# Two two-layer hybrid mixer stacks with FFNs over 272 tokens

A Trainium2 kernel in Tile, and a series of changes to it. Each change is traced through the code, then its result is given.

The kernel runs two mixer1/ffn1 layers on 272 tokens, then two mixer2/ffn2 layers on the last 256, with the residual kept in SBUF as `XR`. `Stream` loads weights in the order that `weight_plan` lists, two chunks per raw block, and splits each chunk into a high and a low F32R tile; `lin` multiplies them in three TensorE passes into the four `lin` PSUM banks, or into `mx` banks where `mx=True`, and an `evac` callback empties each bank. Branch computations are Python generators in `Background`, advanced by `bg.step` after each output feature and completed by `bg.need`. Activations live in tags with a fixed number of slots, such as `t4` with 20 in the first stage and `t1`. Tile draws the semaphores from the recorded accesses and hands out a tag's slots in the order of first writes.

## The inputs

The reference program's inputs, by name, type and shape:

~~~text
x: float32 [1, 256, 1024]
meta: float32 [16, 1024]
norm_mix_g: float32 [2, 1024]
w_in: float32 [2, 1024, 13312]
w_branch: float32 [2, 3, 1024, 1024]
w_out: float32 [2, 1024, 1024]
hg_lb: float32 [2, 1024]
da_lambda: float32 [2, 4, 64]
da_subln_g: float32 [2, 128]
norm_ffn_g: float32 [2, 1024]
w_ffn_in: float32 [2, 1024, 5632]
ffn_conv_w: float32 [2, 3, 5632]
ffn_conv_b: float32 [2, 5632]
w_ffn_out: float32 [2, 2816, 1024]
norm_final_g: float32 [1024]
positions_2: int32 [1, 256]
attn_norm_g_2: float32 [2, 1024]
w_in_2: float32 [2, 1024, 6744]
mla_q_norm_g_2: float32 [2, 256]
mla_w_q_up_2: float32 [2, 256, 384]
mla_kv_norm_g_2: float32 [2, 128]
mla_w_kv_up_2: float32 [2, 128, 512]
conv_w_2: float32 [2, 3, 256]
gla_w_gate_up_2: float32 [2, 16, 128]
gla_b_gate_2: float32 [2, 128]
gla_norm_g_2: float32 [2, 64]
w_branch_2: float32 [2, 4, 256, 1024]
w_out_2: float32 [2, 1024, 1024]
ffn_norm_g_2: float32 [2, 1024]
w_ffn_gate_2: float32 [2, 1024, 2816]
w_ffn_up_2: float32 [2, 1024, 2816]
w_ffn_down_2: float32 [2, 2816, 1024]
final_norm_g_2: float32 [1024]
~~~

## The kernel

This version passes the check below. Parts that the changes do not touch are left out, as marked.

~~~python
import math
from collections import deque
from contextlib import ExitStack
import numpy as np
import concourse.bass as bass
import concourse.tile as tile
from concourse import mybir
from concourse._compat import with_exitstack
F32 = mybir.dt.float32
F32R = mybir.dt.float32r
BF16 = mybir.dt.bfloat16
U8 = mybir.dt.uint8
I32 = mybir.dt.int32
AF = mybir.ActivationFunctionType
ALU = mybir.AluOpType
AX = mybir.AxisListType
P = 128
D = 1024
KD = D // P
SEQ = 256
NM = 16
NT = NM + SEQ
DEPTH = 2
DFF = 2816
KF = DFF // P
EPS = 1e-6
NEG = -1e30
LB_FLOOR = 1e-30
THETA = 10000.0
BR1 = (1, 2, 0)
BR2 = (1, 0, 3, 2)
HP = 0
HPS = 0
HPE = 200
RAWB = 3
AHEAD = 3
HLB = 5
LNEXP = "natural_log_exp_and_others"
IN2 = {}
_o = 0
for _n, _w in (("cq", 256), ("ckv", 128), ("krope", 32), ("cb", 256), ("cc", 256), ("cx", 256),
               ("dq", 256), ("dk", 64), ("dv", 64), ("iq", 256), ("ik", 32), ("iw", 8),
               ("gq", 128), ("gk", 128), ("gv", 256), ("glr", 16), ("gr", 256), ("gate", 4096)):
    IN2[_n] = _o
    _o += _w
LEVELS = (64, 32, 16, 8, 4, 2, 1)
def shape_constants():
    f = np.float32
    t = np.arange(NT, dtype=f)
    def angles(d):
        inv = (f(THETA) ** (-np.arange(0, d, 2, dtype=f) / f(d))).astype(f)
        return (t[:, None] * inv[None, :]).astype(f)
# ... lines 53 to 89 left out
VECS = (("nmix", "norm_mix_g"), ("nffn", "norm_ffn_g"), ("nfin", "norm_final_g"), ("lb", "hg_lb"),
        ("sub", "da_subln_g"), ("amix", "attn_norm_g_2"), ("affn", "ffn_norm_g_2"), ("afin", "final_norm_g_2"),
        ("mq", "mla_q_norm_g_2"), ("mkv", "mla_kv_norm_g_2"), ("cw", "conv_w_2"), ("gb", "gla_b_gate_2"))
VCOL = {}
# ... lines 94 to 98 left out
NVEC = _o
CHUNK = 1024
BLOCK = 2 * CHUNK
def weight_plan():
    units, chunks = {}, []
    def unit(key, kind, w, nk, cols):
        nf = sum(c[1] for c in cols)
        step = max(1, CHUNK // nf)
        for k0 in range(0, nk, step):
            n = min(step, nk - k0)
            chunks.append((n, nf, [(c[2] if len(c) > 2 else w, k0, n, c[0], c[1]) for c in cols]))
        units.setdefault(key, []).append((kind, nk, nf, -(-nk // step)))
    def feats(key, w, nk, c0, nf, first_k=False):
        c = c0
        while c < c0 + nf:
            wd = 512 if first_k and c == c0 and nf >= 512 else 256
            unit(key, "k" if wd == 512 else "f", w, nk, [(c, wd)])
            c += wd
    for li in range(DEPTH):
        w = ("w_in", li)
        o = dict(rq=0, rk=512, rv=1024, rg=2048, hq=3072, hf=4096, hi=5120, hg=6144, dq=7168, dk=8192, dv=9216, mg=10240)
        for g in range(2):
            for i, nm in enumerate(("hf", "hq", "hi", "hg")):
                feats((li, nm, g), w, KD, o[nm] + 512 * g, 512, first_k=(g == 0 and i == 0))
        for g in range(2):
            for nm in ("dk", "dq", "dv"):
                feats((li, nm, g), w, KD, o[nm] + 512 * g, 512)
        for nm in ("rk", "rq"):
            feats((li, nm, 0), w, KD, o[nm], 512)
        for g in range(2):
            for nm in ("rv", "rg"):
                feats((li, nm, g), w, KD, o[nm] + 512 * g, 512)
        for br in BR1:
            feats((li, "mg", br), w, KD, o["mg"] + 1024 * br, 1024)
            feats((li, "wb", br), ("w_branch", li, br), KD, 0, 1024)
        for i in range(2):
            unit((li, "wo", i), "k", ("w_out", li), KD, [(512 * i, 512)])
        for j in range(KF // 2):
            wf = ("w_ffn_in", li)
            if j == 0:
                unit((li, "fi", j), "k", wf, KD, [(0, 256), (DFF, 256)])
            else:
                unit((li, "fi", j), "f", wf, KD, [(256 * j, 256)])
                unit((li, "fi", j), "f", wf, KD, [(DFF + 256 * j, 256)])
        for i in range(2):
            unit((li, "fo", i), "k", ("w_ffn_out", li), KF, [(512 * i, 512)])
    for li in range(DEPTH):
        w = ("w_in_2", li)
        o = IN2
        unit((li, "2a"), "k", w, KD, [(o["iq"], 256), (o["cq"], 256)])
        unit((li, "2misc"), "f", w, KD, [(o["krope"], 32), (o["krope"] + 16, 16), (o["krope"], 16), (o["ik"], 40), (o["glr"], 24)])
        unit((li, "2b"), "f", w, KD, [(o["ckv"], 128), (o["dk"], 128)])
        unit((li, "2dq"), "f", w, KD, [(o["dq"], 256)])
        unit((li, "2gqk"), "f", w, KD, [(o["gq"], 256)])
        unit((li, "2gv"), "f", w, KD, [(o["gv"], 256)])
        unit((li, "2gr"), "f", w, KD, [(o["gr"], 256)])
        unit((li, "2qup"), "f", ("mla_w_q_up_2", li), 2,
             [(96 * h, 64) for h in range(4)] + [(96 * h + 64, 32) for h in range(4)]
# ... lines 157 to 159 left out
        for nm in ("cc", "cx", "cb"):
            unit((li, "2" + nm), "f", w, KD, [(o[nm], 256)])
        for i, br in enumerate(BR2):
            for b in BR2[i + (i > 0):i + 2]:
                feats((li, "2gate", b), w, KD, o["gate"] + 1024 * b, 1024)
            for c in (0, 512):
                unit((li, "2wb", br), "f", ("w_branch_2", li, br), 2, [(c, 512)])
        for i in range(2):
            unit((li, "2wo", i), "k", ("w_out_2", li), KD, [(512 * i, 512)])
# ... lines 169 to 178 left out
def lay_out(x):
    f = np.float32
    _, chunks = weight_plan()
    ws = np.zeros((-(-len(chunks) // 2), P, BLOCK), f)
# ... lines 183 to 196 left out
class Stream:
    def __init__(self, tc, src, chunks, raw_pool, hl_pool, raw_bufs, ahead):
        self.tc, self.nc = tc, tc.nc
        self.src, self.chunks = src, chunks
        self.raw_pool, self.hl_pool = raw_pool, hl_pool
        self.raw_bufs, self.ahead = raw_bufs, ahead
        self.raws, self.parts = {}, {}
        self.small = 4
        self.n_dma = self.n_split = self.n_get = 0
    def _dma(self):
# ... lines 207 to 209 left out
        raw = self.raw_pool.tile([P, BLOCK], F32, name="wraw", tag="wraw")
# ... lines 211 to 219 left out
    def _split(self):
# ... lines 221 to 227 left out
        h = self.hl_pool.tile([P, nk, nf], F32R, name="wh", tag="wh")
        l = self.hl_pool.tile([P, nk, nf], F32R, name="wl", tag="wl")
# ... lines 230 to 235 left out
    def get(self):
        i = self.n_get
        while self.n_split <= min(i + self.ahead, len(self.chunks) - 1):
            self._split()
        self.n_get += 1
        return self.parts.pop(i)
class Background:
    def __init__(self):
        self.lanes = [deque(), deque(), deque()]
        self.turn = 0
        self.credit = 0.0
    def add(self, g, lane=0, key=None):
        self.lanes[lane].append((key, g))
    def _one(self, lane):
        q = self.lanes[lane]
        while q:
            try:
                next(q[0][1])
                return True
            except StopIteration:
                q.popleft()
        return False
# ... lines 258 to 267 left out
    def need(self, *keys):
        def left():
            return [l for l, q in enumerate(self.lanes) if any(k in keys for k, _ in q)]
        while left():
            for l in left():
                self._one(l)
@with_exitstack
def kernel_body(ctx: ExitStack, tc: tile.TileContext, a: dict):
    nc = tc.nc
    V, S, T, G = nc.vector, nc.scalar, nc.tensor, nc.gpsimd
    PSUM = bass.MemoryType.PSUM
    const = ctx.enter_context(tc.tile_pool(name="const", bufs=1))
    rawp = ctx.enter_context(tc.tile_pool(name="rawp", bufs=RAWB))
    hlp = ctx.enter_context(tc.tile_pool(name="hlp", bufs=HLB))
    ps_lin = ctx.enter_context(tc.tile_pool(name="ps_lin", bufs=4, space=PSUM))
    ps_mx = ctx.enter_context(tc.tile_pool(name="ps_mx", bufs=4, space=PSUM))
    pools = {"n4": 20, "n1": 7}
    def t4(name, dt=F32, shape=(P, 4, NT)):
        return pools["act"].tile(list(shape), dt, name=name, tag="t4", bufs=pools["n4"])
    def x4(name, dt=F32, shape=(P, 4, NT)):
        return const.tile(list(shape), dt, name=name, tag="x4", bufs=4)
    def t1(name, dt=F32, shape=(P, 512)):
        return pools["act"].tile(list(shape), dt, name=name, tag="t1", bufs=pools["n1"])
    def sm(name, shape, dt=F32):
        return pools["act"].tile(list(shape), dt, name=name, tag="sm", bufs=24)
    def one(name, shape, dt=F32):
        return pools["act"].tile(list(shape), dt, name=name, tag=name, bufs=1)
    def psm(name, shape):
        return ps_mx.tile(list(shape), F32, name=name, tag="mx")
    tt, ts, stt = V.tensor_tensor, V.tensor_scalar, V.scalar_tensor_tensor
    b1 = ExitStack()
    pools["act"] = b1.enter_context(tc.tile_pool(name="act1", bufs=1))
    xv = const.tile([P, NVEC + KD * NT], F32, name="xv")
    vec, XR = xv[:, 0:NVEC], xv[:, NVEC:].rearrange("p (k t) -> p k t", t=NT)
    c1 = const.tile([P, 3 * P + 4 * NT + 4], F32, name="c1")
    cvw = const.tile([P, DEPTH, 4 * 2 * KF], F32, name="cvw")
    ident = c1[:, 0:P]
    o0 = 3 * P
    cda, sda = c1[:, o0:o0 + NT], c1[:, o0 + NT:o0 + 2 * NT]
    cre, sre = c1[:, o0 + 2 * NT:o0 + 3 * NT], c1[:, o0 + 3 * NT:o0 + 4 * NT]
    ccol = c1[:, o0 + 4 * NT:]
    lmask = const.tile([P, len(LEVELS), P], U8, name="lmask")
    ident_b = const.tile([P, P], BF16, name="ident_b")
    caus_b = const.tile([P, P], BF16, name="caus_b")
    metam_b = const.tile([P, P], BF16, name="metam_b")
    ones = const.tile([P, P], F32, name="ones")
    V.memset(ones, 1.0 / D)
    eps = const.tile([P, 2], F32, name="eps")
    V.memset(eps[:, 0:1], EPS)
    V.memset(eps[:, 1:2], EPS * EPS)
    def vcol(name, i, w=1):
        c = VCOL[name] + i
        return vec[:, c:c + w]
    units, chunks = weight_plan()
    st = Stream(tc, a["ws"], chunks, rawp, hlp, RAWB, AHEAD)
    bg = Background()
    def lin(key, xs, n, evac, nbg=1, each=None, mx=False):
        idx = 0
        for kind, nk, nf, nch in units[key]:
            nft = nf // P
            if kind == "k":
                pss = [ps_lin.tile([P, 512], F32, name="lin", tag="lin") for _ in range(nft)]
                k = 0
                for _ in range(nch):
                    h, l = st.get()
                    for kk in range(h.shape[1]):
                        xh, xl = xs(k)
                        for f in range(nft):
                            hf, lf = h[:, kk, f * P:(f + 1) * P], l[:, kk, f * P:(f + 1) * P]
                            T.matmul(pss[f][:, :n], hf, xh, start=(k == 0), stop=False)
                            T.matmul(pss[f][:, :n], lf, xh, start=False, stop=False)
                            T.matmul(pss[f][:, :n], hf, xl, start=False, stop=(k == nk - 1))
                        k += 1
                for f in range(nft):
                    with tc.high_priority(HPE):
                        evac(idx, pss[f][:, :n])
                    idx += 1
                    if each is not None:
                        each()
                    bg.step(nbg * nk / KD)
            else:
                chs = [st.get() for _ in range(nch)]
                for f in range(nft):
                    ps = psm("linm", (P, 512)) if mx else ps_lin.tile([P, 512], F32, name="lin", tag="lin")
                    k = 0
                    for h, l in chs:
                        for kk in range(h.shape[1]):
                            xh, xl = xs(k)
                            hf, lf = h[:, kk, f * P:(f + 1) * P], l[:, kk, f * P:(f + 1) * P]
                            T.matmul(ps[:, :n], hf, xh, start=(k == 0), stop=False)
                            T.matmul(ps[:, :n], lf, xh, start=False, stop=False)
                            T.matmul(ps[:, :n], hf, xl, start=False, stop=(k == nk - 1))
                            k += 1
                    with tc.high_priority(HPE):
                        evac(idx, ps[:, :n])
                    idx += 1
                    if each is not None:
                        each()
                    bg.step(nbg * nk / KD)
    def act_batch(ops):
        for o, i, fn in ops:
            ins = S.activation(o, i, fn)
        with tc.issue_after(ins.ins), tc.high_priority(HP):
            S.preload_act_table_set(LNEXP)
    def sigmoid(pairs):
        act_batch([(o, i, AF.Sigmoid) for o, i in pairs])
    def silu(o, i, last):
        if last:
            act_batch([(o, i, AF.Silu)])
        else:
            S.activation(o, i, AF.Silu)
    def rsqrt(ms, shape, name, pool=t1, add=EPS):
        u = pool(name + "u", shape=shape)
        r0 = pool(name + "r0", shape=shape)
        r = pool(name + "r", shape=shape)
        S.activation(u, ms, AF.Ln, bias=eps[:shape[0], 0:1] if add == EPS else eps[:shape[0], 1:2])
        S.activation(r0, u, AF.Exp, scale=-0.5)
        stt(u, ms, add, r0, ALU.add, ALU.mult)
        stt(u, u, -0.5, r0, ALU.mult, ALU.mult)
        stt(r, u, 1.5, r0, ALU.add, ALU.mult)
        return r
    def split(h, l, x):
        S.activation(h, x, AF.Copy)
        tt(l, x, h.bitcast(F32), ALU.subtract)
    class XPrep:
        def __init__(self, cols, n):
            self.g, self.n = cols, n
            self.per = 4 if n > SEQ else 2
            self.acc = t1("xacc", shape=(P, n))
            self.h = [x4(f"xh{i}", F32R) for i in range(2)]
            self.l = [x4(f"xl{i}", F32R) for i in range(2)]
            self.x = []
            self.R = None
            self.done = 0
        def square(self, acc, j, x, **kw):
            if j == 0:
                S.activation(acc, x, AF.Square, **kw)
            else:
                sq = t1("xsq", shape=(P, self.n))
                S.activation(sq, x, AF.Square, **kw)
                tt(acc, acc, sq, ALU.add)
        def tile(self, j, x):
            self.x.append(x)
            h, l = self.raw(j)
            S.activation(h, x, AF.Identity, scale=self.g[j])
            stt(l, x, self.g[j], h.bitcast(F32), ALU.mult, ALU.subtract)
            self.sums(j, x)
        def mean(self, acc):
            ms = psm("xms", (P, self.n))
            T.matmul(ms, ones, acc, start=True, stop=True)
            return ms
        def sums(self, j, x):
            self.square(self.acc, j, x)
            if j == KD - 1:
                self.R = rsqrt(self.mean(self.acc), (P, self.n), "xr", t1)
        def normalize(self):
            mk = t4 if self.n > SEQ else t1
            self.h2 = [mk(f"xn{i}", F32R, (P, self.per, self.n)) for i in range(KD // self.per)]
            self.l2 = [mk(f"xm{i}", F32R, (P, self.per, self.n)) for i in range(KD // self.per)]
        def norm(self, n):
            for j in range(self.done, min(KD, self.done + n)):
                u = t1("xnu", shape=(P, self.n))
                stt(u, self.x[j], self.g[j], self.R, ALU.mult, ALU.mult)
                split(*self.xs(j), u)
                self.done += 1
        def raw(self, k):
            return self.h[k // 4][:, k % 4, 0:self.n], self.l[k // 4][:, k % 4, 0:self.n]
        def xs(self, k):
            return self.h2[k // self.per][:, k % self.per], self.l2[k // self.per][:, k % self.per]
    class XPrep2(XPrep):
        def __init__(self, g1, g2, n):
            both = const.tile([P, KD], F32, name="gboth")
            for j in range(KD):
                tt(both[:, j:j + 1], g1[j], g2[j], ALU.mult)
            super().__init__([both[:, j:j + 1] for j in range(KD)], n)
            self.g1 = g1
            self.acc2 = t1("xacc2", shape=(P, n))
            self.means = [const.tile([P, n], F32, name=f"xmean{i}") for i in range(2)]
        def sums(self, j, x):
            self.square(self.acc, j, x)
            self.square(self.acc2, j, x, scale=self.g1[j])
            if j == KD - 1:
                m1, m2 = self.means
                ts(m1, self.mean(self.acc), 1.0, None, ALU.mult)
                stt(m2, m1, EPS, self.mean(self.acc2), ALU.mult, ALU.add)
        def finish(self):
            m1, m2 = self.means
            self.R = rsqrt(m2, (P, self.n), "xr", t1, EPS * EPS)
        def scale_x(self):
            r = rsqrt(self.means[0], (P, self.n), "xr", t1)
            for x, g in zip(self.x, self.g1):
                stt(x, x, g, r, ALU.mult, ALU.mult)
    def gains(name, li):
        return [vcol(name, li * KD + j) for j in range(KD)]
    xp = XPrep(gains("nmix", 0), NT)
    c = 0
    for j in range(0, KD, 2):
        e = NVEC + (j + 2) * NT
        nc.sync.dma_start(xv[:, c:e], a["xv"][:, c:e])
        c = e
        if j < 4:
            st._dma()
    st._split()
    for j in range(KD):
        xp.tile(j, XR[:, j])
    nc.sync.dma_start(c1, a["c1"])
    lmf = t4("lmf", shape=(P, len(LEVELS), P))
    nc.sync.dma_start(lmf, a["lm"].rearrange("p (m q) -> p m q", q=P))
    nc.sync.dma_start(cvw, a["cvw"])
    V.tensor_copy(lmask, lmf)
    for i, t in enumerate((ident_b, caus_b, metam_b)):
        V.tensor_copy(t, c1[:, i * P:(i + 1) * P])
    def rope_tile(out, ps, cR, sR, half, scale, q0=0):
        sw = t1("ropesw", shape=(P, NT - q0))
        out, cR, sR = out[:, q0:], cR[:, q0:], sR[:, q0:]
        for b in range(0, P, 2 * half):
            S.activation(sw[b:b + half], ps[b + half:b + 2 * half], AF.Copy, scale=scale)
            S.activation(sw[b + half:b + 2 * half], ps[b:b + half], AF.Copy, scale=scale)
        stt(out, ps, scale, cR, ALU.mult, ALU.mult)
        tt(sw, sw, sR, ALU.mult)
        tt(out, out, sw, ALU.add)
    def v_natural(vT, name):
        res = t4(name, shape=(P, 2, 4, P))
        for i in range(2):
            pt = psm("pvt", (P, 4, P))
            for h in range(4):
                T.transpose(pt[:, h], vT[:, h, NM + i * P:NM + (i + 1) * P], ident)
            S.activation(res[:, i], pt, AF.Copy)
        return res
    def mixer1(li, xp):
        q0 = NM - 2 if li + 1 == DEPTH else 0
        R = xp.R
        xp.normalize()
        S.preload_act_table_set(LNEXP)
        if li:
            h0, h1 = vcol("lb", 0, 8), vcol("lb", 8, 8)
            m = sm("lbm", (P, 8))
            tt(m, h0, h1, ALU.max)
            lbt = one("lbt", [P, 2, 8], F32)
            for i, h in enumerate((h0, h1)):
                tt(lbt[:, i], h, m, ALU.subtract)
            S.activation(lbt, lbt, AF.Exp)
            tt(m, lbt[:, 0], lbt[:, 1], ALU.add)
            V.reciprocal(m, m)
            for i in range(2):
                tt(lbt[:, i], lbt[:, i], m, ALU.mult)
            ts(lbt[:, 1], lbt[:, 1], LB_FLOOR, None, ALU.max)
        BH = {b: [None, None] for b in range(3)}
        BL = {b: [None, None] for b in range(3)}
        def new_branch(b, g):
            if BH[b][g] is None:
                BH[b][g] = t4(f"bh{b}{g}", F32R)
                BL[b][g] = t4(f"bl{b}{g}", F32R)
        hvst = one("hvst", [P, P], F32)
        hmat = one("hmat", [P, P], F32)
        G.memset(hmat, 0.0)
        hsg = one("hsg", [P, 8, NM], F32)
        def hgrn(g, f, k, q, vT, gt):
            hs = range(4)
            m0 = 64 * g
            qf = t4("hqf")
            tt(qf, q, f, ALU.mult)
            at0 = t4("hat0", shape=(P, 4, SEQ))
            at1 = t1("hat1", shape=(P, 4, P))
            eb, ebt, o = {1: f}, t4("heb"), 0
            for s in (2, 4, 8, 16, 32, 64, 128):
                nb = (NT if s <= NM else SEQ) // s
                eb[s] = ebt.rearrange("p h t -> p (h t)")[:, o:o + 4 * nb].rearrange("p (h b) -> p h b", h=4)
                o += 4 * nb
            def level(qx, mask):
                km = t1("hkm", shape=(P, 4, NM))
# ... lines 539 to 627 left out
        def head_norm(po):
# ... lines 629 to 640 left out
            return o
        def finish(dh, dl, x, sg=None, gcol=None):
            if gcol is None:
                o = t1("fg", shape=tuple(x.shape))
                tt(o, x, sg, ALU.mult)
                split(dh, dl, o)
            else:
                S.activation(dh, x, AF.Identity, scale=gcol)
                stt(dl, x, gcol, dh.bitcast(F32), ALU.mult, ALU.subtract)
        def finish_pair(b, g, hp, o, **kw):
            new_branch(b, g)
            pt = psm("fpt", (P, 2, SEQ))
            for j in range(2):
                for i in range(2):
                    T.transpose(pt[:, j, i * P:(i + 1) * P], o[:, 2 * i + j], ident)
            finish(BH[b][g][:, 2 * hp:2 * hp + 2, NM:], BL[b][g][:, 2 * hp:2 * hp + 2, NM:], pt, **kw)
        def finish_meta(b, po, sg=None, gcol=None):
            o = head_norm(po[:, None, :])
            yield
            pt = psm("fpt", (P, 8, NM))
            T.transpose(pt.rearrange("p h t -> p (h t)"), o[:, 0], ident)
            for g in range(2):
                hs = slice(4 * g, 4 * g + 4)
                finish(BH[b][g][:, :, 0:NM], BL[b][g][:, :, 0:NM], pt[:, hs], None if sg is None else sg[:, hs], gcol)
            yield
        def hgrn_meta():
            po = psm("hmpo", (P, P))
            T.matmul(po, hmat, hvst, start=True, stop=True)
            yield from finish_meta(1, po, sg=hsg)
        def from_t(src, t0):
            return lambda k: tuple(x[:, t0:] for x in src(k))
# ... lines 672 to 721 left out
        def da(g, q, k, vT):
# ... lines 723 to 732 left out
            W = {}
# ... lines 734 to 848 left out
        def ret(g, vT, gt, rcd, rcm):
# ... lines 850 to 868 left out
            for j in range(2):
# ... lines 870 to 884 left out
                yield
                finish_pair(0, g, j, o.rearrange("p i (f c) -> p (i f) c", f=2), sg=gt[:, 2 * j:2 * j + 2, NM:])
                yield
        def ret_meta(rcm):
            ps = psm("rps", (P, 64))
            km, qm = t1("rkm", shape=(P, 4, NM)), t1("rqm", shape=(P, 4, NM))
            V.tensor_copy(km, rk[:, :, 0:NM])
            V.tensor_copy(qm, rq[:, :, 0:NM])
            T.matmul(ps[0:64], km.rearrange("p h t -> p (h t)"), qm, start=True, stop=True)
            at = t1("rat", shape=(64, 64))
            tt(at, ps[0:64], rcm[0:64, 2 * SEQ:2 * SEQ + 64], ALU.mult)
            yield
            po = psm("rpo", (64, 2 * P))
            T.matmul(po, at, rvst, start=True, stop=True)
            o = head_norm(po[:, None, :])
            yield
            pt = psm("fpt", (P, 2, 4, NM))
            for f in range(2):
                T.transpose(pt[:, f].rearrange("p h t -> p (h t)"), o[:, 0, f * P:(f + 1) * P], ident[0:64, 0:64])
            for g in range(2):
                for f in range(2):
                    dh, dl = (x[0][g].rearrange("p (h f) t -> p h f t", f=2)[:, :, f, 0:NM] for x in (BH, BL))
                    finish(dh, dl, pt[:, f, 2 * g:2 * g + 2], rsg[:, f, 2 * g:2 * g + 2])
            yield
        rcd, rcm = x4("rcd", shape=(P, 4, SEQ)), x4("rcm", shape=(P, 2 * SEQ + 64))
        nc.sync.dma_start(rcd, a["rc"][:, 0:4 * SEQ].rearrange("p (h q) -> p h q", q=SEQ))
        nc.sync.dma_start(rcm, a["rc"][:, 4 * SEQ:])
        for g in range(2):
            vT, gt = t4("rv"), t4("rg")
            run_rows((li, "rv", g), vT, 2)
            run_rows((li, "rg", g), gt, 2, t0=q0)
            act_batch([(gt, gt, AF.Silu)])
            for j in range(2):
                for hf in range(2):
                    V.tensor_copy(rsg[:, hf, 2 * g + j], gt[:, 2 * j + hf, 0:NM])
            bg.add(ret(g, vT, gt, rcd, rcm), 1, ("r", g))
        bg.add(ret_meta(rcm), 1, "rm")
        y = [None, None]
        yH, yL = [None, None], [None, None]
        for bi, b in enumerate(BR1):
            sig = [t4("mg0"), t4("mg1")]
            def ev_g(i, ps):
                S.activation(sig[i // 4][:, i % 4, q0:], ps, AF.Copy)
                if i == KD - 1:
                    sigmoid([(t[:, :, q0:], t[:, :, q0:]) for t in sig])
            lin((li, "mg", b), from_t(xp.xs, q0), NT - q0, ev_g, 3)
            if bi == 0:
                y = [t4("y0"), t4("y1")]
            bg.need(*{1: ("hm",), 2: ("dm",), 0: ("rm",)}[b])
            if bi == 2:
                yH = [t4(f"yh{i}", F32R) for i in range(2)]
                yL = [t4(f"yl{i}", F32R) for i in range(2)]
            def ev_b(i, ps):
                sg, yt = sig[i // 4][:, i % 4, q0:], y[i // 4][:, i % 4, q0:]
                if bi == 0:
                    tt(yt, ps, sg, ALU.mult)
                else:
                    tt(sg, ps, sg, ALU.mult)
                    tt(yt, yt, sg, ALU.add)
                if bi == 2:
                    split(yH[i // 4][:, i % 4, q0:], yL[i // 4][:, i % 4, q0:], yt)
            lin((li, "wb", b), lambda k: (BH[b][k // 4][:, k % 4, q0:], BL[b][k // 4][:, k % 4, q0:]), NT - q0, ev_b, 3)
        xp2 = XPrep(gains("nffn", li), NT - q0)
        for i in range(2):
            def ev_o(f, ps):
                j = 4 * i + f
                x = XR[:, j, q0:]
                tt(x, x, ps, ALU.add)
                xp2.tile(j, x)
            lin((li, "wo", i), lambda k: (yH[k // 4][:, k % 4, q0:], yL[k // 4][:, k % 4, q0:]), NT - q0, ev_o)
        return xp2
    def ffn1(li, xp, nxt, last):
        R, n = xp.R, xp.n
        xp.normalize()
        hH = [t4(f"fh{i}", F32R) for i in range(6)]
        hL = [t4(f"fl{i}", F32R) for i in range(6)]
        def conv(ps, ft, first):
            u = ps
            c = t1("cc", shape=(P, n))
            if first:
                u = t1("cu", shape=(P, n))
                tt(u, ps, R, ALU.mult)
            w = cvw[:, li]
            S.activation(c, u, AF.Identity, scale=w[:, 88 + ft:89 + ft], bias=w[:, 132 + ft:133 + ft])
            stt(c[:, 1:], u[:, :n - 1], w[:, 44 + ft:45 + ft], c[:, 1:], ALU.mult, ALU.add)
            stt(c[:, 2:], u[:, :n - 2], w[:, ft:ft + 1], c[:, 2:], ALU.mult, ALU.add)
            return c
# ... lines 972 to 986 left out
        for i in range(2):
            def ev_o(f, ps):
                j = 4 * i + f
                x = XR[:, j, NM if last else 0:]
                tt(x, x, ps, ALU.add)
                nxt.tile(j, x)
# ... lines 993 to 1000 left out
    con2 = ctx.enter_context(tc.tile_pool(name="con2", bufs=1))
    pools["act"] = ctx.enter_context(tc.tile_pool(name="act2", bufs=1))
    def X(j):
        return XR[:, j, NM:]
    xp.finish()
    cos2 = const.tile([P, SEQ], F32, name="cos2")
    sin2 = const.tile([P, SEQ], F32, name="sin2")
    def rotary_tables():
        pi = t1("pos_i", I32, (P, SEQ))
        psrc = a["positions_2"]
        nc.sync.dma_start(pi, bass.AP(tensor=psrc.tensor, offset=psrc.offset, ap=[[0, P], [1, SEQ]]))
        ang, n, r = (t1(f"pos_{x}", shape=(P, SEQ)) for x in "anr")
        V.tensor_copy(ang, pi)
        ts(ang, ang, ccol[:, 0:1], None, ALU.mult)
        big = 1.5 * 2.0 ** 23
        ts(n, ang, 1.0 / (2 * math.pi), big, ALU.mult, ALU.add)
        ts(n, n, -big, None, ALU.add)
        c_1 = 6.28125
        c_2 = float(np.float32(np.round((2 * math.pi - c_1) * 2 ** 21) / 2 ** 21))
        c_3 = 2 * math.pi - c_1 - c_2
        stt(r, n, -c_1, ang, ALU.mult, ALU.add)
        stt(r, n, -c_2, r, ALU.mult, ALU.add)
        stt(r, n, -c_3, r, ALU.mult, ALU.add)
        lim = 3.1415925
        ts(r, r, lim, -lim, ALU.min, ALU.max)
        S.activation(n, r, AF.Sin)
        ts(sin2, n, ccol[:, 1:2], None, ALU.mult)
        stt(r, r, -1.0, r, ALU.mult, ALU.max)
        V.memset(hpi, math.pi / 2)
        S.activation(cos2, r, AF.Sin, scale=-1.0, bias=hpi)
    hpi = const.tile([P, 1], F32, name="hpi")
    rotary_tables()
    bones = con2.tile([P, 2, P], F32, name="bones")
# ... lines 1034 to 1036 left out
    bo64 = con2.tile([P, P], F32, name="bo64")
# ... lines 1038 to 1040 left out
    gup = con2.tile([P, 2, P], F32, name="gup")
# ... lines 1042 to 1044 left out
    N2 = SEQ
    def w2(name, dt=F32, n=2):
        return t1(name, dt, (P, n, N2))
    def half(ts_, k):
        return ts_[k // 2][:, k % 2]
    def mixer2(li, xp):
        R = xp.R
        xp.normalize()
        S.preload_act_table_set(LNEXP)
        CH = {b: w2(f"ch{b}", F32R) for b in range(4)}
        CL = {b: w2(f"cl{b}", F32R) for b in range(4)}
        def rows(dst, scale=1.0):
            def ev(i, ps):
                S.activation(dst[:, i], ps, AF.Copy, scale=scale)
            return ev
# ... lines 1060 to 1096 left out
        def ev_a(i, ps):
            tt((iq if i < 2 else cq)[:, i % 2], ps, R, ALU.mult)
        lin((li, "2a"), xp.raw, N2, ev_a)
        xp.norm(1)
        def ev_misc(i, ps):
            kt = t1("krt", shape=(32, 2, N2))
            tt(kt[:, 0], ps[0:32], tab[0:32, 0], ALU.mult)
            tt(kt[:, 1], ps[32:64], tab[32:64, 1], ALU.mult)
            for q in range(4):
                tt(krr[32 * q:32 * q + 32], kt[:, 0], kt[:, 1], ALU.add)
            for q in range(4):
                tt(ikr[32 * q:32 * q + 32], ps[64:96], R[64:96], ALU.mult)
            tt(glw[96:128], ps[96:128], R[96:128], ALU.mult)
# ... lines 1110 to 1113 left out
        def indexer():
            iw = sm("iw", (P, 2, 8))
            pi = psm("piw", (P, 2, 32))
            for i in range(2):
                T.matmul(pi[:, i], glw[96:128, i * P:(i + 1) * P], ident[96:128, 96:128], start=True, stop=True)
            ts(iw, pi[:, :, 0:8], 1.0 / 16, None, ALU.mult)
            s0, s1 = t1("is0", shape=(P, P)), t1("is1", shape=(P, N2))
            yield
            for h in range(8):
# ... lines 1123 to 1128 left out
                S.activation(rl, ps, AF.Relu)
                for i, (dst, sl) in enumerate(((s0, slice(0, P)), (s1, slice(P, 3 * P)))):
                    if h == 0:
                        ts(dst, rl[:, sl], iw[:, i, h:h + 1], None, ALU.mult)
                    else:
                        stt(dst, rl[:, sl], iw[:, i, h:h + 1], dst, ALU.mult, ALU.add)
# ... lines 1135 to 1137 left out
            for x, dst, n in ((s0, sel0, P), (s1, sel1, N2)):
# ... lines 1139 to 1141 left out
                for it in range(8):
                    V.max(m8, x)
                    V.match_replace(x, m8, x, low)
                    if it % 2:
                        yield
                ts(x, x, low, NEG, ALU.not_equal, ALU.mult)
                tt(x[:, n - P:], x[:, n - P:], causf, ALU.min)
                V.tensor_copy(dst, x)
                yield
        ckv = t1("ckv", shape=(P, N2))
        dkr, dvT = t1("dkr", shape=(P, N2)), t1("dvT", shape=(P, N2))
        qn, kn, vT2 = w2("mqn"), w2("mkn"), w2("mvT")
        qr = t1("mqr", shape=(P, N2))
        def ev_b(i, ps):
            if i == 0:
                tt(ckv, ps, R, ALU.mult)
            else:
                for q in range(2):
                    tt(dkr[64 * q:64 * q + 64], ps[0:64], R[0:64], ALU.mult)
                tt(dvT[64:128], ps[64:128], R[64:128], ALU.mult)
        lin((li, "2b"), xp.raw, N2, ev_b, each=lambda: xp.norm(1), mx=True)
        bg.add(indexer(), 0, 'ix')
        qh, ql = w2("mqh", F32R), w2("mql", F32R)
        kh, kl = w2("mkh", F32R, 1), w2("mkl", F32R, 1)
        sq = t1("msq", shape=(P, 2, N2))
        stt(sq, cq, D / 256, cq, ALU.mult, ALU.mult)
        sk = t1("msk", shape=(P, N2))
        stt(sk, ckv, D / P, ckv, ALU.mult, ALU.mult)
        dq = w2("dq")
        lin((li, "2dq"), xp.raw, N2, lambda i, ps: stt(dq[:, i], ps, 0.125, R, ALU.mult, ALU.mult),
            each=lambda: xp.norm(2), mx=True)
        ms = psm("mms", (P, N2))
        for j in range(2):
            T.matmul(ms, ones, sq[:, j], start=(j == 0), stop=(j == 1))
        Rq = rsqrt(ms, (P, N2), "mq")
        ms = psm("mms", (P, N2))
        T.matmul(ms, ones, sk, start=True, stop=True)
        Rk = rsqrt(ms, (P, N2), "mk")
        for j in range(2):
            gc = vcol("mq", 2 * li + j)
            S.activation(qh[:, j], cq[:, j], AF.Identity, scale=gc)
            stt(ql[:, j], cq[:, j], gc, qh[:, j].bitcast(F32), ALU.mult, ALU.subtract)
        gc = vcol("mkv", li)
        S.activation(kh[:, 0], ckv, AF.Identity, scale=gc)
        stt(kl[:, 0], ckv, gc, kh[:, 0].bitcast(F32), ALU.mult, ALU.subtract)
        tq = t1("mtq", shape=(P, 2, N2))
        msc = 96.0 ** -0.5
        stt(tq[:, 0], cos2, msc, Rq, ALU.mult, ALU.mult)
        stt(tq[:, 1], sin2, msc, Rq, ALU.mult, ALU.mult)
        if li == 0:
            xp.scale_x()
        gq, gk = (t1(n, shape=(P, N2)) for n in ("gq", "gk"))
        def ev_g(i, ps):
            S.activation((gq, gk)[i], ps, AF.Copy, scale=(32.0 ** -0.5, 1.0)[i])
        lin((li, "2gqk"), xp.xs, N2, ev_g)
        gv, gr = w2("gv"), w2("gr")
        lin((li, "2gv"), xp.xs, N2, rows(gv))
        lin((li, "2gr"), xp.xs, N2, rows(gr))
        sg = w2("gsig")
        sigmoid([(sg, gr)])
        tt(gr, gr, sg, ALU.mult)
        def gla():
            pz = psm("gz", (P, N2))
            T.matmul(pz, gup[96:128, li], glw[96:128], start=True, stop=True)
            z, e = t1("gz", shape=(P, N2)), t1("ge", shape=(P, N2))
            ts(z, pz, vcol("gb", li), None, ALU.add)
            stt(e, z, -1.0, z, ALU.mult, ALU.min)
            S.activation(e, e, AF.Exp)
            S.activation(e, e, AF.Ln, bias=1.0)
            stt(z, z, 0.0, e, ALU.min, ALU.subtract)
            pt = psm("gpv", (P, 2, 2, P))
            for j in range(2):
                for i in range(2):
# ... lines 1215 to 1218 left out
            sb, eb = t1("gsb"), t1("geb")
            ts(sb[:, 0:N2], z, 1.0 / 16, None, ALU.mult)
            S.activation(eb[:, 0:N2], sb[:, 0:N2], AF.Exp)
            o, nb = 0, N2
            while nb > 2:
                sv = sb[:, o:o + nb].rearrange("p (b c) -> p b c", c=2)
                tt(sb[:, o + nb:o + nb + nb // 2], sv[:, :, 0], sv[:, :, 1], ALU.add)
                o, nb = o + nb, nb // 2
            S.activation(eb[:, N2:o + nb], sb[:, N2:o + nb], AF.Exp)
            prod, qf = t1("gpr", shape=(P, N2)), t1("gqf", shape=(P, N2))
            tt(prod, gq, gk, ALU.mult)
# ... lines 1230 to 1285 left out
        def ev_q(i, ps):
            if i < 2:
                stt(qn[:, i], ps, msc, Rq, ALU.mult, ALU.mult)
            elif i == 2:
                tt(qr, ps, tq[:, 0], ALU.mult)
            else:
                tt(tq[:, 1], ps, tq[:, 1], ALU.mult)
                tt(qr, qr, tq[:, 1], ALU.add)
# ... lines 1294 to 1304 left out
            def scores(h):
                r, b = 64 * (h % 2), 32 * h
                return [(qn[r:r + 64, h // 2], kn[r:r + 64, h // 2]), (qr[b:b + 32], krr[b:b + 32])]
# ... lines 1308 to 1316 left out
            def scores(h):
                r = 64 * (h % 2)
                return [(dq[r:r + 64, h // 2], dkr[r:r + 64])]
# ... lines 1320 to 1325 left out
        def ev_cb(i, ps):
            y = t1("cy", shape=(P, N2))
            wc = [vcol("cw", 6 * li + 2 * j + i) for j in range(3)]
            u = cx[:, i]
            ts(y, u, wc[2], None, ALU.mult)
            stt(y[:, 1:], u[:, :N2 - 1], wc[1], y[:, 1:], ALU.mult, ALU.add)
            stt(y[:, 2:], u[:, :N2 - 2], wc[0], y[:, 2:], ALU.mult, ALU.add)
            tt(y, y, ps, ALU.mult)
            split(CH[1][:, i], CL[1][:, i], y)
        lin((li, "2cb"), xp.xs, N2, ev_cb, 2)
        y = [None, None]
        gates = {}
        def gate(b):
            sig = gates[b] = [w2("mg") for _ in range(4)]
            def ev_gate(i, ps):
                S.activation(half(sig, i), ps, AF.Copy)
                if i == KD - 1:
                    sigmoid([(t, t) for t in sig])
            lin((li, "2gate", b), xp.xs, N2, ev_gate, 2)
        for bi, b in enumerate(BR2):
# ... lines 1346 to 1350 left out
            bg.need(b)
            if bi == 3:
                yH = [w2("yh", F32R) for _ in range(4)]
                yL = [w2("yl", F32R) for _ in range(4)]
            def ev_br(i, ps):
                sg, yt = half(sig, i), half(y, i)
                if bi == 0:
                    tt(yt, ps, sg, ALU.mult)
                else:
                    tt(sg, ps, sg, ALU.mult)
                    tt(yt, yt, sg, ALU.add)
                if bi == 3:
                    split(half(yH, i), half(yL, i), yt)
            lin((li, "2wb", b), lambda k: (CH[b][:, k], CL[b][:, k]), N2, ev_br, 2)
        xp2 = XPrep(gains("affn", li), N2)
        for i in range(2):
            def ev_o(f, ps):
                j = 4 * i + f
                tt(X(j), X(j), ps, ALU.add)
                xp2.tile(j, X(j))
            lin((li, "2wo", i), lambda k: (half(yH, k), half(yL, k)), N2, ev_o)
        return xp2
    gat = con2.tile([P, 4, 3, P], F32, name="gat")
    G.memset(gat, 0.0)
    cneg = con2.tile([P, P], U8, name="cneg")
    V.tensor_scalar(cneg, c1[:, P:2 * P], -1.0, None, ALU.is_lt)
    negt = con2.tile([P, P], F32, name="negt")
    V.memset(negt, NEG)
    class Output:
        def __init__(self):
            self.acc = t1("nacc", shape=(P, N2))
            self.pt = {}
            self.po = [[psm(f"po{i}{j}", (P, 4, P)) for j in range(2)] for i in range(2)]
        def tile(self, j, x):
            if j == 0:
                S.activation(self.acc, x, AF.Square)
            else:
                sq = t1("xsq", shape=(P, N2))
                S.activation(sq, x, AF.Square)
                tt(self.acc, self.acc, sq, ALU.add)
            xg = t1("xg", shape=(P, N2))
            S.activation(xg, x, AF.Identity, scale=vcol("afin", j))
            for i in range(2):
                T.transpose(self.po[i][j // 4][:, j % 4], xg[:, i * P:(i + 1) * P], ident)
        def finish(self):
            ms = ps_lin.tile([P, 512], F32, name="oms", tag="lin")
            for i in range(2):
                T.matmul(ms[:, i:i + 1], self.acc[:, i * P:(i + 1) * P], ones[:, 0:1], start=True, stop=True)
            r = rsqrt(ms[:, 0:2], (P, 2), "or", lambda n, shape: sm(n, shape))
            for i in range(2):
                for j in range(2):
                    v = t1("ot")
                    if j:
                        S.activation(v, self.po[i][j], AF.Identity, scale=r[:, i:i + 1])
                    else:
                        ts(v, self.po[i][j].rearrange("p a c -> p (a c)"), r[:, i:i + 1], None, ALU.mult)
                    nc.sync.dma_start(a["out"][0, i * P:(i + 1) * P, 512 * j:512 * j + 512], v)
    def ffn2(li, xp, nxt):
        R = xp.R
        xp.normalize()
        hH = [w2("fh", F32R) for _ in range(KF // 2)]
        hL = [w2("fl", F32R) for _ in range(KF // 2)]
        for j in range(KF // 2):
            gs = {}
# ... lines 1415 to 1430 left out
        for i in range(2):
            def ev_o(f, ps):
                j = 4 * i + f
                tt(X(j), X(j), ps, ALU.add)
                nxt.tile(j, X(j))
# ... lines 1436 to 1442 left out
def kernel(**inputs):
# ... lines 1444 to 1452 left out
    for name, v in given.items():
        arrays[f"in_{name}_dram"] = v
        args[name] = nc.dram_tensor(f"in_{name}_dram", v.shape, mybir.dt.from_np(v.dtype), kind="ExternalInput").ap()
    args["out"] = nc.dram_tensor("out_0_dram", (1, SEQ, D), F32, kind="ExternalOutput").ap()
# ... lines 1457 to 1461 left out
~~~

## The check

Each version is built for the chip and then run in the instruction-level simulator with its race detector on. The run must end, and the outputs must be finite and agree with the reference within bounds. A version can fail by a data race (a PSUM bank conflict among them), a semaphore race, a deadlock, NaN or inf, wrong values, a read of memory that it has not written, or a refusal by the build. The simulator fills memory that was never written with NaN and refuses most reads of bytes that still belong to an earlier tile. Tile gives a tile its slot at its first write; tiles of one tag take their slots in the order in which the code first writes them, while other ready work may be reordered; a deadlock over slots is found when the kernel is built.

## Change 1, to the kernel above

~~~diff
--- before.py
+++ after.py
@@ -128,8 +128,9 @@
         for g in range(2):
             for nm in ("rv", "rg"):
                 feats((li, nm, g), w, KD, o[nm] + 512 * g, 512)
-        for br in BR1:
-            feats((li, "mg", br), w, KD, o["mg"] + 1024 * br, 1024)
+        for i, br in enumerate(BR1):
+            for b in BR1[i + (i > 0):i + 2]:
+                feats((li, "mg", b), w, KD, o["mg"] + 1024 * b, 1024)
             feats((li, "wb", br), ("w_branch", li, br), KD, 0, 1024)
         for i in range(2):
             unit((li, "wo", i), "k", ("w_out", li), KD, [(512 * i, 512)])
@@ -281,7 +282,7 @@
     hlp = ctx.enter_context(tc.tile_pool(name="hlp", bufs=HLB))
     ps_lin = ctx.enter_context(tc.tile_pool(name="ps_lin", bufs=4, space=PSUM))
     ps_mx = ctx.enter_context(tc.tile_pool(name="ps_mx", bufs=4, space=PSUM))
-    pools = {"n4": 20, "n1": 7}
+    pools = {"n4": 19, "n1": 7}
     def t4(name, dt=F32, shape=(P, 4, NT)):
         return pools["act"].tile(list(shape), dt, name=name, tag="t4", bufs=pools["n4"])
     def x4(name, dt=F32, shape=(P, 4, NT)):
@@ -310,8 +311,9 @@
     ident_b = const.tile([P, P], BF16, name="ident_b")
     caus_b = const.tile([P, P], BF16, name="caus_b")
     metam_b = const.tile([P, P], BF16, name="metam_b")
-    ones = const.tile([P, P], F32, name="ones")
-    V.memset(ones, 1.0 / D)
+    ones = const.tile([P, 3, P], F32, name="ones")
+    for i, v in enumerate((D, P, 256)):
+        V.memset(ones[:, i], 1.0 / v)
     eps = const.tile([P, 2], F32, name="eps")
     V.memset(eps[:, 0:1], EPS)
     V.memset(eps[:, 1:2], EPS * EPS)
@@ -414,7 +416,7 @@
             self.sums(j, x)
         def mean(self, acc):
             ms = psm("xms", (P, self.n))
-            T.matmul(ms, ones, acc, start=True, stop=True)
+            T.matmul(ms, ones[:, 0], acc, start=True, stop=True)
             return ms
         def sums(self, j, x):
             self.square(self.acc, j, x)
@@ -441,7 +443,7 @@
                 tt(both[:, j:j + 1], g1[j], g2[j], ALU.mult)
             super().__init__([both[:, j:j + 1] for j in range(KD)], n)
             self.g1 = g1
-            self.acc2 = t1("xacc2", shape=(P, n))
+            self.acc, self.acc2 = (const.tile([P, n], F32, name=f"xacc{i}") for i in range(2))
             self.means = [const.tile([P, n], F32, name=f"xmean{i}") for i in range(2)]
         def sums(self, j, x):
             self.square(self.acc, j, x)
@@ -921,13 +923,18 @@
         bg.add(ret_meta(rcm), 1, "rm")
         y = [None, None]
         yH, yL = [None, None], [None, None]
-        for bi, b in enumerate(BR1):
-            sig = [t4("mg0"), t4("mg1")]
+        gates = {}
+        def gate(b):
+            sig = gates[b] = [t4("mg0"), t4("mg1")]
             def ev_g(i, ps):
                 S.activation(sig[i // 4][:, i % 4, q0:], ps, AF.Copy)
                 if i == KD - 1:
                     sigmoid([(t[:, :, q0:], t[:, :, q0:]) for t in sig])
             lin((li, "mg", b), from_t(xp.xs, q0), NT - q0, ev_g, 3)
+        for bi, b in enumerate(BR1):
+            for nb in BR1[bi + (bi > 0):bi + 2]:
+                gate(nb)
+            sig = gates.pop(b)
             if bi == 0:
                 y = [t4("y0"), t4("y1")]
             bg.need(*{1: ("hm",), 2: ("dm",), 0: ("rm",)}[b])
@@ -1164,18 +1171,18 @@
         qh, ql = w2("mqh", F32R), w2("mql", F32R)
         kh, kl = w2("mkh", F32R, 1), w2("mkl", F32R, 1)
         sq = t1("msq", shape=(P, 2, N2))
-        stt(sq, cq, D / 256, cq, ALU.mult, ALU.mult)
+        tt(sq, cq, cq, ALU.mult)
         sk = t1("msk", shape=(P, N2))
-        stt(sk, ckv, D / P, ckv, ALU.mult, ALU.mult)
+        tt(sk, ckv, ckv, ALU.mult)
         dq = w2("dq")
         lin((li, "2dq"), xp.raw, N2, lambda i, ps: stt(dq[:, i], ps, 0.125, R, ALU.mult, ALU.mult),
             each=lambda: xp.norm(2), mx=True)
         ms = psm("mms", (P, N2))
         for j in range(2):
-            T.matmul(ms, ones, sq[:, j], start=(j == 0), stop=(j == 1))
+            T.matmul(ms, ones[:, 2], sq[:, j], start=(j == 0), stop=(j == 1))
         Rq = rsqrt(ms, (P, N2), "mq")
         ms = psm("mms", (P, N2))
-        T.matmul(ms, ones, sk, start=True, stop=True)
+        T.matmul(ms, ones[:, 1], sk, start=True, stop=True)
         Rk = rsqrt(ms, (P, N2), "mk")
         for j in range(2):
             gc = vcol("mq", 2 * li + j)
@@ -1395,7 +1402,7 @@
         def finish(self):
             ms = ps_lin.tile([P, 512], F32, name="oms", tag="lin")
             for i in range(2):
-                T.matmul(ms[:, i:i + 1], self.acc[:, i * P:(i + 1) * P], ones[:, 0:1], start=True, stop=True)
+                T.matmul(ms[:, i:i + 1], self.acc[:, i * P:(i + 1) * P], ones[:, 0, 0:1], start=True, stop=True)
             r = rsqrt(ms[:, 0:2], (P, 2), "or", lambda n, shape: sm(n, shape))
             for i in range(2):
                 for j in range(2):
~~~

The change computes mixer1's gates one branch ahead, in plan and code, cuts the t4 tag from 20 slots to 19, gives ones three scales, and moves XPrep2's accumulators to const. Two things are to be checked: whether 19 t4 slots cover every tile live at once when y is first written, and whether weight_plan lists the mg and wb units in the order mixer1 consumes them.

`normalize` makes two `xn` and two `xm` tiles in t4, read by every gate including branch 0's. `BH` and `BL` are 3 x 2 x 2 = 12 tiles; a `ret` group short of its `finish_pair` holds `gt` and `vT`, or `vn` after its first stage, instead. At bi = 0 the slice `BR1[0:2]` calls `gate(1)` and `gate(2)` ahead of y, which adds four gate tiles. That is 20 against 19, so branch 2's `mg1`, first written by `S.activation(sig[i // 4][:, i % 4, q0:], ps, AF.Copy)` at i = 4, has no slot; y is not even reached.

Branch 1's gate tiles are read last by `tt(yt, ps, sg, ALU.mult)`, which writes y, and y is first written after `mg1`. Features 4 to 7 of `gate(2)` keep all four `lin` banks while their copies wait, so the wb matmuls that would release `BH` and `BL` get no bank. `gate(0)`, the last reader of `xn` and `xm`, stands behind them.

The plan's slice gives mg 1, mg 2, wb 1, mg 0, wb 2, wb 0, exactly mixer1's order. The slots alone close the circle.

Verdict: it deadlocks.

Result: the version deadlocked.

~~~text
DeadlockException: Deadlock detected!
Tile mg1_4497 (needed by I-4657, InstActivation from kernel.py::930) is waiting for a slot of tag 't4' of pool 'act1' (bufs=19); all of that tag's slots are held by bh00_3897, bh01_4219, bh10_1585, bh11_2417, bh20_2658, bh21_3228, bl00_3898, bl01_4220, bl10_1586, bl11_2418, bl20_2659, bl21_3229, mg0_4099, mg0_4496, mg1_4100, xm0_168, xm1_169, xn0_166, xn1_167.
Tile lin_4761 (needed by I-4762, InstMatmult from kernel.py::359) is waiting for a slot of tag 'lin' (without tag= or offset=, a tile's tag is its name) of pool 'ps_lin' (bufs=4); all of that tag's slots are held by lin_4632, lin_4658, lin_4694, lin_4720.
[cut]
~~~

## Change 2, to the kernel above

~~~diff
--- before.py
+++ after.py
@@ -32,9 +32,9 @@
 HP = 0
 HPS = 0
 HPE = 200
-RAWB = 3
-AHEAD = 3
-HLB = 5
+RAWB = 2
+AHEAD = 2
+HLB = 4
 LNEXP = "natural_log_exp_and_others"
 IN2 = {}
 _o = 0
@@ -128,8 +128,9 @@
         for g in range(2):
             for nm in ("rv", "rg"):
                 feats((li, nm, g), w, KD, o[nm] + 512 * g, 512)
-        for br in BR1:
-            feats((li, "mg", br), w, KD, o["mg"] + 1024 * br, 1024)
+        for i, br in enumerate(BR1):
+            for b in BR1[i + (i > 0):i + 2]:
+                feats((li, "mg", b), w, KD, o["mg"] + 1024 * b, 1024)
             feats((li, "wb", br), ("w_branch", li, br), KD, 0, 1024)
         for i in range(2):
             unit((li, "wo", i), "k", ("w_out", li), KD, [(512 * i, 512)])
@@ -310,8 +311,9 @@
     ident_b = const.tile([P, P], BF16, name="ident_b")
     caus_b = const.tile([P, P], BF16, name="caus_b")
     metam_b = const.tile([P, P], BF16, name="metam_b")
-    ones = const.tile([P, P], F32, name="ones")
-    V.memset(ones, 1.0 / D)
+    ones = const.tile([P, 3, P], F32, name="ones")
+    for i, v in enumerate((D, P, 256)):
+        V.memset(ones[:, i], 1.0 / v)
     eps = const.tile([P, 2], F32, name="eps")
     V.memset(eps[:, 0:1], EPS)
     V.memset(eps[:, 1:2], EPS * EPS)
@@ -414,7 +416,7 @@
             self.sums(j, x)
         def mean(self, acc):
             ms = psm("xms", (P, self.n))
-            T.matmul(ms, ones, acc, start=True, stop=True)
+            T.matmul(ms, ones[:, 0], acc, start=True, stop=True)
             return ms
         def sums(self, j, x):
             self.square(self.acc, j, x)
@@ -441,7 +443,7 @@
                 tt(both[:, j:j + 1], g1[j], g2[j], ALU.mult)
             super().__init__([both[:, j:j + 1] for j in range(KD)], n)
             self.g1 = g1
-            self.acc2 = t1("xacc2", shape=(P, n))
+            self.acc, self.acc2 = (const.tile([P, n], F32, name=f"xacc{i}") for i in range(2))
             self.means = [const.tile([P, n], F32, name=f"xmean{i}") for i in range(2)]
         def sums(self, j, x):
             self.square(self.acc, j, x)
@@ -921,13 +923,18 @@
         bg.add(ret_meta(rcm), 1, "rm")
         y = [None, None]
         yH, yL = [None, None], [None, None]
-        for bi, b in enumerate(BR1):
-            sig = [t4("mg0"), t4("mg1")]
+        gates = {}
+        def gate(b):
+            sig = gates[b] = [t4("mg0"), t4("mg1")]
             def ev_g(i, ps):
                 S.activation(sig[i // 4][:, i % 4, q0:], ps, AF.Copy)
                 if i == KD - 1:
                     sigmoid([(t[:, :, q0:], t[:, :, q0:]) for t in sig])
             lin((li, "mg", b), from_t(xp.xs, q0), NT - q0, ev_g, 3)
+        for bi, b in enumerate(BR1):
+            for nb in BR1[bi + (bi > 0):bi + 2]:
+                gate(nb)
+            sig = gates.pop(b)
             if bi == 0:
                 y = [t4("y0"), t4("y1")]
             bg.need(*{1: ("hm",), 2: ("dm",), 0: ("rm",)}[b])
@@ -1164,18 +1171,18 @@
         qh, ql = w2("mqh", F32R), w2("mql", F32R)
         kh, kl = w2("mkh", F32R, 1), w2("mkl", F32R, 1)
         sq = t1("msq", shape=(P, 2, N2))
-        stt(sq, cq, D / 256, cq, ALU.mult, ALU.mult)
+        tt(sq, cq, cq, ALU.mult)
         sk = t1("msk", shape=(P, N2))
-        stt(sk, ckv, D / P, ckv, ALU.mult, ALU.mult)
+        tt(sk, ckv, ckv, ALU.mult)
         dq = w2("dq")
         lin((li, "2dq"), xp.raw, N2, lambda i, ps: stt(dq[:, i], ps, 0.125, R, ALU.mult, ALU.mult),
             each=lambda: xp.norm(2), mx=True)
         ms = psm("mms", (P, N2))
         for j in range(2):
-            T.matmul(ms, ones, sq[:, j], start=(j == 0), stop=(j == 1))
+            T.matmul(ms, ones[:, 2], sq[:, j], start=(j == 0), stop=(j == 1))
         Rq = rsqrt(ms, (P, N2), "mq")
         ms = psm("mms", (P, N2))
-        T.matmul(ms, ones, sk, start=True, stop=True)
+        T.matmul(ms, ones[:, 1], sk, start=True, stop=True)
         Rk = rsqrt(ms, (P, N2), "mk")
         for j in range(2):
             gc = vcol("mq", 2 * li + j)
@@ -1395,7 +1402,7 @@
         def finish(self):
             ms = ps_lin.tile([P, 512], F32, name="oms", tag="lin")
             for i in range(2):
-                T.matmul(ms[:, i:i + 1], self.acc[:, i * P:(i + 1) * P], ones[:, 0:1], start=True, stop=True)
+                T.matmul(ms[:, i:i + 1], self.acc[:, i * P:(i + 1) * P], ones[:, 0, 0:1], start=True, stop=True)
             r = rsqrt(ms[:, 0:2], (P, 2), "or", lambda n, shape: sm(n, shape))
             for i in range(2):
                 for j in range(2):
~~~

The change computes mixer1's gates one branch ahead, lowers RAWB, AHEAD and HLB by one each, gives ones three scales, and moves XPrep2's accumulators to const. Two things are to be checked: whether the two wraw and four wh/wl slots cover all chunks Stream holds at once, and whether the 20 t4 slots cover xn, xm, BH, BL, y and two branches' sig together.

For an "f" unit `lin` holds `chs = [st.get() for _ in range(nch)]`; with 256 columns a chunk carries 4 k-tiles, so nch is 2. `get` splits through index i + 2, hence chunks i - 1 to i + 2 are held: four `wh` and four `wl`, equal to HLB. A raw block serves two chunks and is done with once both are split; the prologue's `st._dma()` at j = 0 and 2 fills two slots. These counts fit.

In t4, `xn` and `xm` take 4 slots, `BH` and `BL` 12. At bi = 0 `BR1[0:2]` runs `gate(1)` and `gate(2)`, adding 4. All 20 are taken when `ev_b` must first write y0 by `tt(yt, ps, sg, ALU.mult)`.

Branch 1's gate tiles are released only by that same `tt`. Its `BH` and `BL` need all 8 wb features, but features 0 to 3 fill the four `lin` banks, unevacuated, so feature 4 has none. Branch 2's gates and the remaining `BH` and `BL` wait for later wb products, and `xn`, `xm` for `gate(0)`, all behind wb 1. y0 never gets its slot: deadlock.

Verdict: it deadlocks.

Result: the version deadlocked.

~~~text
DeadlockException: Deadlock detected!
Tile y0_4741 (needed by I-4778, InstTensorTensor from kernel.py::947) is waiting for a slot of tag 't4' of pool 'act1' (bufs=20); all of that tag's slots are held by bh00_3889, bh01_4211, bh10_1577, bh11_2409, bh20_2650, bh21_3220, bl00_3890, bl01_4212, bl10_1578, bl11_2410, bl20_2651, bl21_3221, mg0_4091, mg0_4488, mg1_4092, mg1_4489, xm0_166, xm1_167, xn0_164, xn1_165.
Tile lin_4877 (needed by I-4878, InstMatmult from kernel.py::359) is waiting for a slot of tag 'lin' (without tag= or offset=, a tile's tag is its name) of pool 'ps_lin' (bufs=4); all of that tag's slots are held by lin_4753, lin_4779, lin_4815, lin_4841.
[cut]
~~~

## Change 3, to the kernel above

~~~diff
--- before.py
+++ after.py
@@ -1197,9 +1197,7 @@
         gv, gr = w2("gv"), w2("gr")
         lin((li, "2gv"), xp.xs, N2, rows(gv))
         lin((li, "2gr"), xp.xs, N2, rows(gr))
-        sg = w2("gsig")
-        sigmoid([(sg, gr)])
-        tt(gr, gr, sg, ALU.mult)
+        act_batch([(gr, gr, AF.Silu)])
         def gla():
             pz = psm("gz", (P, N2))
             T.matmul(pz, gup[96:128, li], glw[96:128], start=True, stop=True)
~~~

The change replaces mixer2's sigmoid into gsig and the following multiply with one in-place Silu activation on gr through act_batch. Two things are to be checked: whether gr holds gr times its sigmoid, under a table set containing Silu, before gla reads it, and whether the t1 tag's slots are still freed in time for each first write once gsig is gone.

`lin((li, "2gr"), xp.xs, N2, rows(gr))` fills both halves of `gr` by ScalarE copies from PSUM. `act_batch` then issues one ScalarE activation whose input and output are the same [128, 2, 256] elements, so each element is replaced only by its own result, and Tile orders it after both copies. Silu is x times sigmoid(x), the former product. The Trainium skill ("ScalarE: Activation LUTs") says that the back end places a table load before every activation that needs one, and `with tc.issue_after(ins.ins)` queues the LNEXP preload behind the Silu. `def gla()` stands below, so its reads of `gr` are traced after the Silu and depend on it. The finished product is what it reads.

`gsig` was a t1 tile first written by the Sigmoid and last read by the `tt` on the next line; `ev_br` binds its own `sg`. The remaining t1 tiles keep their order of first writes. At each first write the live set is the former one, or that set less `gsig`, so none waits for an additional release, and the t1 rotation loses only a claimant.

Verdict: it passes the check.

Result: the version passed the check.
